# A change to a kernel

A Trainium2 kernel in Tile for eight cores. Each change is traced through the code before it is run; then its result is given, and at the end why.

## The inputs

From the reference program:

~~~python
D_MODEL = 1024
BATCH = 1
SEQ = 1024
DEPTH = 1
CHUNK = 64
Q_BLOCK = 128
PLE_DIM = 256
DEEPNORM_ALPHA = (2 * DEPTH) ** 0.25
DEEPNORM_BETA = (8 * DEPTH) ** -0.25
LN_EPS = 1e-5
RMS_EPS = 1e-6
MIX_WIDTH = D_MODEL
HEAD_DIM = 64
POOL_WIDTH = MIX_WIDTH // 4
POOL_GROUPS = 4
POOL_GROUP_DIM = POOL_WIDTH // POOL_GROUPS
POOL_WINDOWS = (2, 4, 8, 16)
SSD_WIDTH = 3 * MIX_WIDTH // 8
SSD_HEADS = SSD_WIDTH // HEAD_DIM
SSD_GROUPS = 2
SSD_STATE = 128
SSD_CONV = 4
SSD_XBC_WIDTH = SSD_WIDTH + 2 * SSD_GROUPS * SSD_STATE
SB_WIDTH = MIX_WIDTH - POOL_WIDTH - SSD_WIDTH
SB_HEADS = SB_WIDTH // HEAD_DIM
COL_POOL = 0
COL_Z = COL_POOL + POOL_WIDTH
COL_XBC = COL_Z + SSD_WIDTH
COL_DT = COL_XBC + SSD_XBC_WIDTH
COL_Q = COL_DT + SSD_HEADS
COL_K = COL_Q + SB_WIDTH
COL_V = COL_K + SB_WIDTH
IN_COLS = COL_V + SB_WIDTH
D_FF = ((8 * D_MODEL // 3 + 255) // 256) * 256
FFN_CONV = 3
kernel_name = 'hybrid_pool_ssd_stickbreak_deepnorm_trunk'
~~~

The reference program's inputs, by name, type and shape, before any split over the cores:

~~~text
x: bfloat16 [1, 1024, 1024]
p: bfloat16 [1, 1, 1024, 256]
w_in: bfloat16 [1, 1024, 2694]
pool_w: bfloat16 [1, 4, 64, 64]
pool_scale: bfloat16 [1, 256]
ssd_conv_w: bfloat16 [1, 4, 896]
ssd_conv_b: bfloat16 [1, 896]
ssd_dt_bias: bfloat16 [1, 6]
ssd_a_log: bfloat16 [1, 6]
ssd_d: bfloat16 [1, 6]
ssd_norm_w: bfloat16 [1, 384]
w_out: bfloat16 [1, 1024, 1024]
ln1_g: bfloat16 [1, 1024]
ln1_b: bfloat16 [1, 1024]
ffn_w_up: bfloat16 [1, 1024, 5632]
ffn_conv_w: bfloat16 [1, 3, 5632]
ffn_conv_b: bfloat16 [1, 5632]
ffn_w_down: bfloat16 [1, 2816, 1024]
ln2_g: bfloat16 [1, 1024]
ln2_b: bfloat16 [1, 1024]
ple_w_gate: bfloat16 [1, 1024, 1024]
ple_w_proj: bfloat16 [1, 256, 1024]
~~~

## The kernel

This version passes the check below. Parts that the changes do not touch are left out, as marked.

~~~python
from contextlib import ExitStack
import concourse.bass as bass
import concourse.tile as tile
from concourse import mybir
from concourse.libnrt import CoreAddress, get_dma_mask_from_physical, logical_to_physical_core_id
BF = mybir.dt.bfloat16
F32 = mybir.dt.float32
ACT = mybir.ActivationFunctionType
OP = mybir.AluOpType
GROUPS = [list(range(8))]
ALPHA = 2.0 ** 0.25
NEG = -1.0e30
DEP = mybir.DependencyInfo(mybir.DependencyClass.Sync, mybir.DependencyReason.DATA)
_DUMP = ()
def input_shard_spec():
    return {}
def kernel(tc, ins, outs):
    nc = tc.nc
    es = ExitStack()
    ds = bass.ds
    pid_s = nc.sync.partition_id()
    pid_v = nc.vector.partition_id()
    pid_a = nc.scalar.partition_id()
    cst = es.enter_context(tc.sbuf_pool(name="cst", bufs=1))
    wts = es.enter_context(tc.sbuf_pool(name="wts", bufs=1))
    dmp = [0]
    def dump(name, ap, parts=128):
# ... lines 28 to 32 left out
        t = cst.tile([128, 1024], BF, name="dump")
        nc.vector.memset(t[:], 0.0)
        dst = t[0:parts, 0:n]
# ... lines 36 to 41 left out
        dmp[0] += 1
    def exchange(out_ap, in_ap, repeat=None, rearrange=None, stream=None):
        with tc.collective(replica_groups=GROUPS, shared_outs=[out_ap], sems=1, stream=stream) as cc:
            inc = cc.remote_dma_broadcast_einops(
                out_ap, in_ap, remote_sem=cc.sems[0], repeat=repeat, rearrange=rearrange)
            cc.wait_inc(cc.sems[0], inc, acquire=[out_ap])
    def after(inst, *earlier):
        for e in earlier:
            tc.add_manual_dep(inst.ins, e.ins.name, DEP, reason="load order")
    pre = []
    def load(out, in_, *gates, depth=4):
        d = nc.sync.dma_start(out=out, in_=in_)
        after(d, *gates)
        if len(pre) >= depth:
            after(d, pre[-depth])
        pre.append(d)
        return d
    x = ins["x"][0]
    win = ins["w_in"][0].rearrange("(k p) c -> p k c", p=128)
    xkv = cst.tile([128, 1024], BF, name="xkv")
    xtok = cst.tile([128, 1024], BF, name="xtok")
    xhal = cst.tile([32, 1024], BF, name="xhal")
    ms = ExitStack()
    ET = mybir.EngineType
# ... lines 66 to 70 left out
    wxa = wip.tile([128, 8, 512], BF, name="wxa")
    wxb = wip.tile([128, 8, 384], BF, name="wxb")
    wdt = wip.tile([128, 8, 6], BF, name="wdt")
    wk = wip.tile([128, 8, 384], BF, name="wk")
    wv = wip.tile([128, 8, 384], BF, name="wv")
    wq = wip.tile([128, 8, 384], BF, name="wq")
    wp = wip.tile([128, 8, 256], BF, name="wp")
    dg = wip.tile([128, 28, 128], BF, name="dg", tag="dgz")
    prmc = cst.tile([28, 128], BF, name="prmc")
    prm = cst.tile([21, 128], BF, name="prm")
    cbr = mxp.tile([128, 896], BF, name="cbr")
    nc.vector.memset(cbr[:], 0.0)
    hp = cst.tile([128, 3, 6], BF, name="hp")
    pwb = cst.tile([128, 2, 128], BF, name="pwb")
    rows = lambda h: h[:].flatten().rearrange("(t p) -> t p", p=128)
    mhalf = cst.tile([128, 2], F32, name="mhalf")
    nc.vector.memset(mhalf[:], -0.5)
    warm = cst.tile([128, 2], F32, name="warm")
    nc.scalar.activation(warm[:], mhalf[:], ACT.Softplus)
    nc.scalar.dma_start(out=xhal[0:16, :], in_=x[ds((pid_a * 64 + 1008) % 1024, 16), :])
    nc.scalar.dma_start(out=xhal[16:32, :], in_=x[ds(pid_a * 64 + 496, 16), :])
    nc.scalar.dma_start(out=prmc[:], in_=rows(ins["ssd_conv_w"]))
    for i, n in enumerate(("ssd_dt_bias", "ssd_a_log")):
        nc.scalar.dma_start(out=hp[:, i, :], in_=ins[n][0].partition_broadcast(128))
    nc.scalar.dma_start(out=cbr[0:1, :], in_=ins["ssd_conv_b"][0:1, :])
    nc.scalar.dma_start(out=wdt[:], in_=win[:, :, 1536:1542])
    nc.sync.dma_start(out=wxa[:, 0:4, :], in_=win[:, 0:4, 640:1152])
# ... lines 98 to 105 left out
    nc.sync.dma_start(out=wp[:], in_=win[:, :, 0:256])
    nc.sync.dma_start(out=hp[:, 2, :], in_=ins["ssd_d"][0].partition_broadcast(128))
    nc.sync.dma_start(out=prm[0:2, :], in_=rows(ins["pool_scale"]))
    nc.sync.dma_start(out=prm[2:5, :], in_=rows(ins["ssd_norm_w"]))
    nc.sync.dma_start(out=prm[5:13, :], in_=rows(ins["ln1_g"]))
    nc.sync.dma_start(out=prm[13:21, :], in_=rows(ins["ln1_b"]))
    wrm = mxp.tile([128, 512], BF, name="wrm")
    nc.vector.memset(wrm[:], 0.0)
    ident = cst.tile([128, 128], BF, name="ident")
    nc.gpsimd.memset(ident[:], 1.0)
    nc.gpsimd.affine_select(out=ident[:], in_=ident[:], compare_op=OP.is_equal, fill=0.0,
                            base=0, pattern=[[-1, 128]], channel_multiplier=1)
    nones = cst.tile([128, 128], BF, name="nones")
    nc.vector.memset(nones[:], -1.0)
    ones = cst.tile([128, 128], F32, name="ones")
    nc.vector.memset(ones[:], 1.0)
    ahi = 1.1875
    al = cst.tile([128, 2, 128], BF, name="al")
    for i, v in enumerate((ahi, ALPHA - ahi)):
        nc.gpsimd.tensor_scalar(al[:, i, :], ident[:], v, None, OP.mult)
    idh = cst.tile([128, 128], BF, name="idh")
    nc.gpsimd.tensor_scalar(idh[:], ident[:], 0.5, None, OP.mult)
    hrow = cst.tile([128, 128], BF, name="hrow")
    nc.vector.memset(hrow[:], 0.5)
    blk = cst.tile([128, 2], F32, name="blk")
# ... lines 131 to 133 left out
    nzt = cst.tile([128, 8], F32, name="nzt")
    nc.vector.memset(nzt[:], 1.0)
    nc.vector.memset(nzt[:, 0:1], 0.0)
    nz = cst.tile([128, 1], F32, name="nz")
    nc.vector.tensor_copy(nz[:], nzt[:, ds(pid_v, 1)])
    iz = cst.tile([128, 1], F32, name="iz")
    nc.vector.tensor_scalar(iz[:], nz[:], -1.0, 1.0, OP.mult, OP.add)
    qz = mxp.tile([128, 3, 2, 128], BF, name="qz")
    nc.vector.memset(qz[0:64, :, 1, :], 0.0)
    nc.vector.memset(qz[64:128, :, 0, :], 0.0)
    hsend = mxp.tile([128, 8, 2, 48], BF, name="hsend")
    nc.vector.memset(hsend[:, 0, 0, :], 0.0)
    acc3 = mxp.tile([128, 768], BF, name="acc3")
    accv = acc3[:].rearrange("p (h c) -> p h c", c=128)
    nc.vector.memset(accv[:, :, 0:64], 0.0)
    m1 = cst.tile([128, 128], F32, name="m1")
    nc.gpsimd.affine_select(out=m1[:], in_=ones[:], compare_op=OP.is_gt, fill=0.0,
                            base=0, pattern=[[-1, 128]], channel_multiplier=1)
    nc.gpsimd.memset(m1[64:128, 0:64], 0.0)
    m2 = cst.tile([128, 128], F32, name="m2")
    nc.gpsimd.affine_select(out=m2[:], in_=ones[:], compare_op=OP.is_ge, fill=0.0,
                            base=0, pattern=[[1, 128]], channel_multiplier=-1)
    nc.gpsimd.memset(m2[0:64, 64:128], 0.0)
    ngm = cst.tile([128, 128], BF, name="ngm")
    nc.gpsimd.memset(ngm[:], 0.0)
    nc.gpsimd.affine_select(out=ngm[:], in_=ngm[:], compare_op=OP.is_ge, fill=NEG,
                            base=0, pattern=[[1, 128]], channel_multiplier=-1)
    nc.gpsimd.memset(ngm[0:64, 64:128], NEG)
    wtab = cst.tile([128, 896], BF, name="wtab")
    nc.gpsimd.memset(wtab[:], 0.0)
    nc.gpsimd.affine_select(out=wtab[:], in_=wtab[:], compare_op=OP.is_gt, fill=NEG,
                            base=-384, pattern=[[1, 896]], channel_multiplier=-1)
    ntri = cst.tile([128, 128], BF, name="ntri")
    nc.gpsimd.memset(ntri[:], -1.0)
    nc.gpsimd.affine_select(out=ntri[:], in_=ntri[:], compare_op=OP.is_ge, fill=0.0,
                            base=0, pattern=[[-1, 128]], channel_multiplier=1)
    cnt = cst.tile([128, 2, 64], F32, name="cnt")
    nc.gpsimd.iota(cnt[:], pattern=[[0, 2], [1, 64]], base=1, channel_multiplier=0,
                   allow_small_or_imprecise_dtypes=True)
    nc.gpsimd.memset(pwb[:], 0.0)
    for g in range(4):
        o = 64 * (g % 2)
        nc.sync.dma_start(out=pwb[o:o + 64, g // 2, o:o + 64], in_=ins["pool_w"][0, g])
    psu = es.enter_context(tc.psum_pool(name="psu", bufs=2))
    psm = es.enter_context(tc.psum_pool(name="psm", bufs=3))
    pso = es.enter_context(tc.psum_pool(name="pso", bufs=1))
    def pt(shape, dt=F32, name="m"):
        return psm.tile(shape, dt, name=name, tag="m")
    def spin(n):
        w = psu.tile([128, 512], F32, name="spin", tag="u")
        for i in range(n):
            nc.tensor.matmul(w[:], lhsT=wrm[:, 0:128], rhs=wrm[:], start=True, stop=True)
    spin(8)
    xT = mxp.tile([128, 8, 2, 80], BF, name="xT")
    pab = [pt([128, 4, 2, 64], BF) for i in range(2)]
    for k in range(8):
        nc.tensor.transpose(pab[k // 4][:, k % 4, :, :].rearrange("p b t -> p (b t)"), xtok[:, k * 128:(k + 1) * 128], ident[:])
    p1 = pt([128, 8, 32], BF)
    for k in range(8):
        nc.tensor.transpose(p1[:, k, :], xhal[:, k * 128:(k + 1) * 128], ident[0:32, 0:32])
    xTm = mxp.tile([128, 8, 128], BF, name="xTm")
# ... lines 195 to 203 left out
    pcc = cst.tile([128, 28], F32, name="pcc")
    nc.vector.tensor_copy(pcc[:], pcv[:])
    dg = wip.tile([128, 28, 128], BF, name="dg", tag="dgz")
# ... lines 207 to 216 left out
    u = mxp.tile([128, 7, 2, 67], BF, name="u")
# ... lines 218 to 227 left out
    xkT = mxp.tile([128, 8, 128], BF, name="xkT")
    pxk = [psu.tile([128, 4, 128], BF, name="pxk", tag="u") for i in range(2)]
# ... lines 230 to 236 left out
    dtr = mxp.tile([128, 6], F32, name="dtr")
    nc.vector.tensor_add(dtr[:], pdt[:], hp[:, 0, :])
    dt = mxp.tile([128, 6], F32, name="dt")
    nc.scalar.activation(dt[:], dtr[:], ACT.Softplus)
    ea_log = mxp.tile([128, 6], F32, name="ea_log")
    nc.scalar.activation(ea_log[:], hp[:, 1, :], ACT.Exp)
    adt = mxp.tile([128, 6], F32, name="adt")
    nc.vector.scalar_tensor_tensor(adt[:], dt[:], -1.0, ea_log[:], OP.mult, OP.mult)
    adt2 = mxp.tile([128, 2, 6], F32, name="adt2")
    for b in range(2):
        nc.vector.tensor_scalar(adt2[:, b, :], adt[:], blk[:, b:b + 1], None, OP.mult)
    adtM = mxp.tile([128, 6, 128], F32, name="adtM", tag="adtM")
    nc.gpsimd.tensor_tensor(adtM[:], m2[:].unsqueeze(1).to_broadcast([128, 6, 128]),
                            adt[:].unsqueeze(2).to_broadcast([128, 6, 128]), OP.mult)
    kvE = mxp.tile([128, 8, 768], BF, name="kvE")
    srecv = mxp.tile([128, 8, 108], F32, name="srecv")
    hprev = mxp.tile([128, 8, 2, 48], BF, name="hprev")
    ce = ExitStack()
    cc = ce.enter_context(tc.collective(replica_groups=GROUPS, shared_outs=[kvE[:], srecv[:], hprev[:]], sems=3))
    def send(i, out_ap, in_ap, **kw):
        inc = cc.remote_dma_broadcast_einops(out_ap, in_ap, remote_sem=cc.sems[i], **kw)
        cc.wait_inc(cc.sems[i], inc, acquire=[out_ap])
    kvs = mxp.tile([128, 768], BF, name="kvs")
    pk = pt([128, 3, 128])
# ... lines 261 to 265 left out
    cmask = cst.tile([128, 4, 64], BF, name="cmask")
    for j in range(4):
        nc.vector.tensor_copy(cmask[:, j, :], wtab[:, ds(pid_v * 64 + (384 - 128 * j), 64)])
    inv = cst.tile([128, 2, 2, 64], F32, name="inv")
    for t in range(2):
        for hf in range(2):
# ... lines 272 to 275 left out
    icnt = cst.tile([128, 2, 64], F32, name="icnt")
# ... lines 277 to 289 left out
    dec = mxp.tile([128, 4, 6], F32, name="dec")
    nc.scalar.activation(dec[:], pdd[:], ACT.Exp)
    tot = dec[:, 2:4, :]
    E6 = mxp.tile([128, 6, 128], BF, name="E6")
    G6 = mxp.tile([128, 6, 128], BF, name="G6")
    def block_decays(g):
        pde = psu.tile([128, 3, 128], F32, name="pde", tag="u")
        nc.tensor.matmul(pde[:], lhsT=m1[:], rhs=adtM[:, 3 * g:3 * g + 3, :], start=True, stop=False)
        nc.tensor.matmul(pde[:], lhsT=ident[:], rhs=ngm[:].unsqueeze(1).to_broadcast([128, 3, 128]),
                         start=False, stop=True)
        nc.scalar.activation(E6[:, 3 * g:3 * g + 3, :], pde[:], ACT.Exp)
    th = mxp.tile([128, 7, 128], F32, name="th", tag="th")
    xa = mxp.tile([128, 7, 128], BF, name="xa")
    fl = lambda a: a.rearrange("p t c -> p (t c)")
    pcs = []
    for t0, t1 in ((0, 4), (4, 7)):
        pc_ = psu.tile([128, 4, 128], F32, name="pconv", tag="u")
# ... lines 307 to 330 left out
    xst = mxp.tile([128, 6, 64], BF, name="xst")
    nc.vector.tensor_copy(xst[:].rearrange("p h c -> p (h c)"), ptr[:, 0:3, :].rearrange("p t c -> p (t c)"))
    btok = mxp.tile([128, 2, 128], BF, name="btok")
# ... lines 334 to 336 left out
    u0 = mxp.tile([128, 2, 2, 80], F32, name="u0")
    pu = psu.tile([128, 2, 160], F32, name="pu", tag="u")
# ... lines 339 to 342 left out
    xdt = mxp.tile([128, 6, 64], BF, name="xdt")
    nc.vector.tensor_tensor(xdt[:], xst[:], bch(dt[:]), OP.mult)
    xdd = mxp.tile([128, 6, 64], BF, name="xdd")
    nc.vector.tensor_tensor(xdd[:], xdt[:], bch(dec[:, 0, :]), OP.mult)
    nc.scalar.copy(u0[:], pu[:].rearrange("p t (b c) -> p t b c", b=2))
    ssend = mxp.tile([128, 8, 108], F32, name="ssend")
    nc.gpsimd.tensor_copy(ssend[:, :, 96:108],
                          tot.rearrange("p b h -> p (b h)").unsqueeze(1).to_broadcast([128, 8, 12]))
    xsD = mxp.tile([128, 6, 64], BF, name="xsD")
    def block_states():
        for b in range(2):
            pst = pt([128, 384])
# ... lines 355 to 368 left out
    wz = wip.tile([128, 8, 384], BF, name="wz", tag="dgz")
    load(wz[:, 0:4, :], win[:, 0:4, 256:640], sst)
    load(wz[:, 4:8, :], win[:, 4:8, 256:640], sst)
    wo = wts.tile([128, 8, 1024], BF, name="wo")
# ... lines 373 to 375 left out
    wpj = wts.tile([128, 2, 1024], BF, name="wpj")
    for k in range(2):
        load(wpj[:, k, :], ins["ple_w_proj"][0, k * 128:k * 128 + 128, :])
    ptok = cst.tile([128, 256], BF, name="ptok")
    load(ptok[0:64, :], ins["p"][0, 0][ds(pid_s * 64, 64), :])
    load(ptok[64:128, :], ins["p"][0, 0][ds(pid_s * 64 + 512, 64), :])
    wg = wts.tile([128, 8, 1024], BF, name="wg")
# ... lines 383 to 385 left out
    fprm = cst.tile([8, 352], BF, name="fprm")
# ... lines 387 to 392 left out
    wup = wts.tile([128, 8, 2, 352], BF, name="wup")
# ... lines 394 to 397 left out
    units = [(7, 6), (5, 4), (3,), (2,), (1,), (0,)]
    def scores(ps, u):
        if len(u) == 2:
            for s, kb in enumerate(u):
# ... lines 402 to 420 left out
    s2 = mxp.tile([128, 2, 2, 80], F32, name="s2")
    s4 = mxp.tile([128, 2, 2, 80], F32, name="s4")
    s8 = mxp.tile([128, 2, 80], F32, name="s8")
    s16 = mxp.tile([128, 2, 80], F32, name="s16")
    pw = mxp.tile([128, 2, 2, 64], F32, name="pw")
    pd = mxp.tile([128, 2, 2, 64], BF, name="pd")
# ... lines 427 to 429 left out
    H = lambda L, s: L[:, s * 384:(s + 1) * 384]
# ... lines 431 to 433 left out
    zt = mxp.tile([128, 384], F32, name="zt")
    zg = mxp.tile([128, 384], F32, name="zg")
    pz = pu = None
    for i, un in enumerate(units):
        ps = psu.tile([128, 768], F32, name="ps", tag="u")
        scores(ps, un)
        kept[i] = ps
        L = mxp.tile([128, 768], BF, name="L%d" % i)
        nc.scalar.activation(L[:], ps[:], ACT.Softplus)
        Ls.append(L)
        if i == 1:
            a5 = mxp.tile([128, 384], BF, name="a5")
            nc.vector.tensor_add(a5[:], H(Ls[0], 0), H(Ls[0], 1))
            a4 = mxp.tile([128, 384], BF, name="a4")
# ... lines 448 to 450 left out
            sdec = mxp.tile([128, 6, 8, 16], F32, name="sdec", tag="th")
            ssta = mxp.tile([128, 6, 8, 16], F32, name="ssta", tag="adtM")
            sout = mxp.tile([128, 6, 8, 16], F32, name="sout")
# ... lines 454 to 469 left out
        if 2 <= i < 5:
            nacc = mxp.tile([128, 768], BF, name="acc%d" % (4 - i))
# ... lines 472 to 482 left out
    po = pso.tile([128, 3, 128], F32, name="po", tag="po")
    def seg(ps, a, b, lhsT, rhs_of):
        c = a
        while c < b:
            e = min(b, (c // 512 + 1) * 512)
            nc.tensor.matmul(ps[:, c:e], lhsT=lhsT, rhs=rhs_of(c, e), start=False, stop=True, skip_group_check=True)
            c = e
    def weights(i):
# ... lines 491 to 493 left out
        else:
            ps = psu.tile([128, 768], F32, name="ps", tag="u")
# ... lines 496 to 504 left out
        W = wpool.tile([128, 768], BF, name="W")
        nc.scalar.activation(W[:], ps[:], ACT.Exp)
        return W
    def values(i, W, first, last):
        un = units[i]
        for h in range(6):
            o = 64 * (h % 2)
            vl = lambda kb: kvE[:, kb, 384 + h * 64:384 + h * 64 + 64]
            def mm(c0, c1, kb, rhs):
                nc.tensor.matmul(po[o:o + 64, h // 2, c0:c1], lhsT=vl(kb), rhs=rhs,
                                 start=first and h < 2, stop=last, skip_group_check=True)
# ... lines 516 to 520 left out
    mixT = cst.tile([128, 8, 128], BF, name="mixT")
    y1 = mxp.tile([128, 6, 64], F32, name="y1")
    hg = mxp.tile([128, 384], F32, name="hg")
    sq = mxp.tile([128, 384], F32, name="sq")
    ss = mxp.tile([128, 2], F32, name="ss")
    hgn = mxp.tile([128, 384], BF, name="hgn")
    Wt = {}
    order = [4, 5, 0, 1, 2, 3]
    for n, i in enumerate(order):
        Wt[i] = weights(i)
        if n == 0:
                pprm = pt([128, 21], BF)
                nc.tensor.transpose(pprm[:], prm[:], ident[0:21, 0:21])
                pc = cst.tile([128, 21], F32, name="pc")
# ... lines 535 to 547 left out
        if n == 3:
# ... lines 549 to 558 left out
            for g in range(2):
                nc.scalar.activation(sq[:, g * 192:(g + 1) * 192], hg[:, g * 192:(g + 1) * 192], ACT.Square,
                                     accum_out=ss[:, g:g + 1])
            nc.vector.tensor_scalar(ss[:], ss[:], 1.0 / 192.0, 1e-6, OP.mult, OP.add)
            gp.tensor_tensor(ss[:], ss[:], mhalf[:], OP.pow)
            for g in range(2):
                nc.vector.tensor_scalar(hgn[:, g * 192:(g + 1) * 192], hg[:, g * 192:(g + 1) * 192], ss[:, g:g + 1],
                                        None, OP.mult)
        if n == 4:
            pmx = pt([128, 2, 128])
            for t in range(2):
                nc.tensor.matmul(pmx[:, t, :], lhsT=pwb[:, t, :], rhs=pd[:, t, :, :].rearrange("p b c -> p (b c)"),
                                 start=True, stop=True)
            for t in range(2):
                nc.vector.tensor_scalar(mixT[:, t, :], pmx[:, t, :], pc[:, t:t + 1], None, OP.mult)
        if n == 5:
            pth = pt([128, 3, 128], BF)
            for t in range(3):
                nc.tensor.transpose(pth[:, t, :], hgn[:, t * 128:(t + 1) * 128], ident[:])
            for t in range(3):
                nc.vector.tensor_scalar(mixT[:, 2 + t, :], pth[:, t, :], pc[:, 2 + t:3 + t], None, OP.mult)
        if n >= 1:
            values(order[n - 1], Wt[order[n - 1]], n == 1, False)
    wi.close()
    ltp = es.enter_context(tc.sbuf_pool(name="ltp", bufs=1, side="right", reuse_waits="tile"))
    bc = ltp.tile([128, 2, 1024], BF, name="bc")
    st = cst.tile([128, 2, 6], F32, name="st")
    pwo = [pt([128, 512]) for n in range(2)]
    for n in range(2):
        for i in range(2):
            nc.tensor.matmul(pwo[n][:], lhsT=al[:, i, :], rhs=xtok[:, n * 512:(n + 1) * 512], start=i == 0, stop=False)
    for k in range(5):
        for n in range(2):
            nc.tensor.matmul(pwo[n][:], lhsT=mixT[:, k, :], rhs=wo[:, k, n * 512:(n + 1) * 512], start=False, stop=False)
    values(3, Wt[3], False, True)
    for t in range(3):
        nc.vector.tensor_copy(mixT[:, 5 + t, :], po[:, t, :])
    pT = cst.tile([128, 2, 128], BF, name="pT")
    pp = psu.tile([128, 2, 128], BF, name="pp", tag="u")
    for k in range(2):
        nc.tensor.transpose(pp[:, k, :], ptok[:, k * 128:(k + 1) * 128], ident[:])
    nc.scalar.copy(pT[:], pp[:])
    dump("mixT", mixT[:])
    for n in range(2):
        for k in range(5, 8):
            nc.tensor.matmul(pwo[n][:], lhsT=mixT[:, k, :], rhs=wo[:, k, n * 512:(n + 1) * 512], start=False, stop=k == 7)
        nc.vector.bn_stats(st[:, n, :], pwo[n][:])
    def ln_scale(st):
        mv = cst.tile([128, 2], F32, name="mv")
        nc.vector.bn_aggr(mv[:], st[:].rearrange("p a b -> p (a b)"))
        rs = cst.tile([128, 1], F32, name="rs")
        nc.vector.tensor_scalar(rs[:], mv[:, 1:2], 1e-5, None, OP.add)
        nc.gpsimd.tensor_tensor(rs[:], rs[:], mhalf[:, 0:1], OP.pow)
        return mv, rs
    ppj = psu.tile([128, 1024], F32, name="pf", tag="u")
    for n in range(2):
# ... lines 615 to 617 left out
    p1 = pt([128, 3, 8], BF)
    for t in range(3):
        n = 128 if t < 2 else 96
        nc.tensor.transpose(p1[0:n, t, :], fprm[:, t * 128:t * 128 + n], ident[0:8, 0:8])
    spin(3)
    mv, rs = ln_scale(st)
    xh = cst.tile([128, 1024], BF, name="xh")
    x1s = cst.tile([128, 8, 128], BF, name="x1s")
    xm = [cst.tile([128, 512], F32, name="xm%d" % n) for n in range(2)]
    nmu = cst.tile([128, 1], F32, name="nmu")
    nc.vector.tensor_scalar(nmu[:], mv[:, 0:1], -1.0, None, OP.mult)
    nc.scalar.activation(xm[1][:], pwo[1][:], ACT.Identity, bias=nmu[:])
    nc.vector.tensor_scalar(xm[0][:], pwo[0][:], mv[:, 0:1], None, OP.subtract)
    for q in range(4):
        src = xm[q // 2][:, (q % 2) * 256:(q % 2) * 256 + 256]
        nc.vector.tensor_scalar(xh[:, q * 256:q * 256 + 256], src, rs[:], None, OP.mult)
    fc = cst.tile([128, 3, 8], F32, name="fc")
    nc.vector.tensor_copy(fc[:, 0:2, :], p1[:, 0:2, :])
    nc.vector.tensor_copy(fc[0:96, 2, :], p1[0:96, 2, :])
    for n in range(2):
        for hf in range(2):
            pool, tag = ((psm, "m"), (pso, "po"), (psu, "u"), (psm, "m"))[2 * n + hf]
            pxh = pool.tile([128, 2, 128], BF, name="pxh", tag=tag)
            ks = [4 * n + 2 * hf + i for i in range(2)]
            for i, k in enumerate(ks):
                nc.tensor.transpose(pxh[:, i, :], xh[:, k * 128:(k + 1) * 128], ident[:])
            for i, k in enumerate(ks):
                o, src = x1s[:, k, :], pxh[:, i, :]
                if hf:
                    nc.scalar.activation(o, src, ACT.Identity, bias=pc[:, 13 + k:14 + k], scale=pc[:, 5 + k:6 + k])
                else:
                    nc.vector.tensor_scalar(o, src, pc[:, 5 + k:6 + k], pc[:, 13 + k:14 + k], OP.mult, OP.add)
    pj = cst.tile([128, 1024], BF, name="pj")
    nc.scalar.copy(pj[:], ppj[:])
    ms.close()
    mx.close()
    ms = ExitStack()
    ms.enter_context(tc.manual_schedule(engines={ET.PE, ET.Activation, ET.DVE, ET.Pool}))
    fx = es.enter_context(tc.sbuf_pool(name="fx", bufs=1))
    wdn = [ltp.tile([128, 8, 1024], BF, name="wdn%d" % t) for t in range(2)]
    dsrc = ins["ffn_w_down"][0].rearrange("(r q) c -> r q c", r=8)
    def load_dn(tl, t, *gate):
        n = 128 if t < 2 else 96
        for r in range(0, 8, 2):
            load(tl[0:n, r:r + 2, :], dsrc[r:r + 2, t * 128:t * 128 + n, :].rearrange("r q c -> q r c"),
                 *gate)
    wdn.append(fx.tile([128, 8, 1024], BF, name="wdn2"))
    x1E = fx.tile([128, 2, 8, 4, 128], BF, name="x1E", tag="big")
    with tc.collective(replica_groups=GROUPS, shared_outs=[x1E[:]], sems=2, stream="x1") as cc:
        for b in range(2):
            dst = x1E[:, b].rearrange("p r k c -> p r (k c)")
            inc = cc.remote_dma_broadcast_einops(
                dst, x1s[:, 4 * b:4 * b + 4, :].rearrange("p k c -> p (k c)"), remote_sem=cc.sems[b],
                repeat="R p f -> S p R f")
            cc.wait_inc(cc.sems[b], inc, acquire=[dst])
    x1T = lambda k: x1s[:, k, :]
    sg = fx.tile([128, 1024], F32, name="sg")
    pgt = [pt([128, 512]) for n in range(2)]
    for h in range(2):
        for n in range(2):
            for k in range(4 * h, 4 * h + 4):
                nc.tensor.matmul(pgt[n][:], lhsT=x1T(k), rhs=wg[:, k, n * 512:(n + 1) * 512],
                                 start=k == 0, stop=k == 7)
    for n in range(2):
        nc.scalar.activation(sg[:, n * 512:(n + 1) * 512], pgt[n][:], ACT.Tanh, scale=0.5)
    ple = fx.tile([128, 1024], BF, name="ple")
    nc.vector.scalar_tensor_tensor(ple[:], sg[:], 1.0, pj[:], OP.add, OP.mult)
    pdn = [pt([128, 512]) for n in range(2)]
    for k in range(8):
        for i in range(2):
            nc.tensor.matmul(pdn[k // 4][:, (k % 4) * 128:(k % 4 + 1) * 128], lhsT=x1T(k), rhs=al[:, i, :],
                             start=k % 4 == 0 and i == 0, stop=False, skip_group_check=True)
    cbuf = es.enter_context(tc.sbuf_pool(name="cbuf", bufs=2))
    ffr = []
    mms = []
    def up(pf, g, t, n, ks):
        for b in range(2):
            for k in ks:
                mms.append(nc.tensor.matmul(
                    pf[0:n, b * 512:(b + 1) * 512], lhsT=wup[:, k, g, t * 128:t * 128 + n],
                    rhs=x1E[:, k // 4, :, k % 4, b * 64:(b + 1) * 64], start=k == 0, stop=k == 7))
    for t in range(3):
        n = 128 if t < 2 else 96
        cs = []
        for g in range(2):
            pf = psu.tile([128, 1024], F32, name="pf", tag="u")
            for ks in (range(4), range(4, 8)) if t == 0 and g == 0 else (range(8),):
                up(pf, g, t, n, ks)
            if t == 0 and g == 0:
                for i in range(3):
                    load_dn(wdn[i], i, mms[-1])
                for i, nm in enumerate(("ln2_g", "ln2_b")):
                    load(bc[:, i, :], ins[nm][0].partition_broadcast(128))
            c = cbuf.tile([128, 1024], F32, name="c%d" % g)
            nc.scalar.activation(c[0:n, :], pf[0:n, :], ACT.Identity, bias=fc[0:n, t, 6 + g:7 + g],
                                 scale=fc[0:n, t, 4 + g:5 + g])
            nc.vector.scalar_tensor_tensor(c[0:n, 1:1024], pf[0:n, 0:1023], fc[0:n, t, 2 + g:3 + g], c[0:n, 1:1024],
                                           OP.mult, OP.add)
            nc.vector.scalar_tensor_tensor(c[0:n, 2:1024], pf[0:n, 0:1022], fc[0:n, t, g:g + 1], c[0:n, 2:1024],
                                           OP.mult, OP.add)
            cs.append(c)
        sl = cbuf.tile([128, 1024], F32, name="sl")
        nc.scalar.activation(sl[0:n, :], cs[0][0:n, :], ACT.Silu)
        asd = fx.tile([128, 8, 2, 64], BF, name="asd%d" % t)
        nc.vector.tensor_tensor(asd[0:n].rearrange("p s b c -> p b s c"),
                                sl[0:n, :].rearrange("p (b s c) -> p b s c", b=2, s=8),
                                cs[1][0:n, :].rearrange("p (b s c) -> p b s c", b=2, s=8), OP.mult)
        fr = fx.tile([128, 8, 128], BF, name="ffr%d" % t)
        exchange(fr[0:n], asd[0:n].rearrange("p s b c -> p s (b c)"), rearrange="R p S f -> S p R f",
                 stream="a%d" % t)
        ffr.append(fr)
    for n in range(2):
        nc.tensor.matmul(pdn[n][:], lhsT=idh[:], rhs=ple[:, n * 512:(n + 1) * 512],
                         start=False, stop=False, skip_group_check=True)
    for t in range(3):
        n = 128 if t < 2 else 96
        for hf in range(2):
            for r in range(8):
                w = 512 if t < 2 or hf == 0 else 256
                nc.tensor.matmul(pdn[hf][:, 0:w], lhsT=ffr[t][0:n, r, :],
                                 rhs=wdn[t][0:n, r, hf * 512:hf * 512 + w],
                                 start=False, stop=t == 2 and r == 7, skip_group_check=True)
    for r in range(8):
        nc.tensor.matmul(pdn[1][:, 256:512], lhsT=ffr[2][0:96, r, :], rhs=wdn[2][0:96, r, 768:1024],
                         start=False, stop=r == 7, skip_group_check=True)
    st2 = cst.tile([128, 3, 6], F32, name="st2")
    nc.vector.bn_stats(st2[:, 0, :], pdn[0][:])
    for n in range(2):
        nc.vector.bn_stats(st2[:, 1 + n, :], pdn[1][:, n * 256:n * 256 + 256])
    mv, rs = ln_scale(st2)
    nmr = cst.tile([128, 1], F32, name="nmr2")
    cuts = ((0, 256), (256, 512), (512, 1024))
    fin = [fx.tile([128, b - a], BF, name="fin%d" % n) for n, (a, b) in enumerate(cuts)]
    xo = [fx.tile([128, b - a], F32 if n < 2 else BF, name="xo%d" % n) for n, (a, b) in enumerate(cuts)]
    for n, (a, b) in enumerate(cuts[:2]):
        nc.vector.scalar_tensor_tensor(xo[n][:], pdn[0][:, a:b], mv[:, 0:1], bc[:, 0, a:b], OP.subtract, OP.mult)
    nc.vector.scalar_tensor_tensor(nmr[:], mv[:, 0:1], -1.0, rs[:], OP.mult, OP.mult)
    nc.scalar.activation(xo[2][:], pdn[1][:], ACT.Identity, bias=nmr[:], scale=rs[:])
    for n, (a, b) in enumerate(cuts[:2]):
        nc.vector.scalar_tensor_tensor(fin[n][:], xo[n][:], rs[:], bc[:, 1, a:b], OP.mult, OP.add)
    nc.vector.tensor_mul(fin[2][:], xo[2][:], bc[:, 0, 512:1024])
    nc.vector.tensor_add(fin[2][:], fin[2][:], bc[:, 1, 512:1024])
    finE = [fx.tile([128, 8, b - a], BF, name="finE%d" % n) for n, (a, b) in enumerate(cuts)]
    def store(n, r, src):
        for b, q in enumerate((nc.sync, nc.scalar)):
            dst = outs[0][0, b * 512:(b + 1) * 512, cuts[n][0]:cuts[n][1]].rearrange("(r i) c -> i r c", r=8)
            q.dma_start(out=dst[:, r, :], in_=src[b * 64:b * 64 + 64])
    ms.close()
    with tc.collective(replica_groups=GROUPS, shared_outs=[f[:] for f in finE], sems=3, stream="out") as cc:
        for arm in tc.SwitchCoreId([ET.Pool, ET.SP, ET.Activation], n=128):
            rank = arm.logical % 8
            base = arm.logical - rank
            root = logical_to_physical_core_id(base, arm.node_id_4)
            to = CoreAddress.from_physical(root)
            mask = lambda c: get_dma_mask_from_physical(logical_to_physical_core_id(c, arm.node_id_4), root)
            if rank:
                for n in range(3):
                    cc.remote_dma(finE[n][:, rank, :], fin[n][:], remote_sem=cc.sems[n], pid=to.pnc,
                                  routing_id=to.rid, dma_engine_mask=mask(arm.logical))
            else:
                cc.wait_entry_barrier(synchronizes=[f[:] for f in finE])
                total = sum(bin(mask(base + r)).count("1") for r in range(1, 8))
                for n in range(3):
                    cc.wait_inc(cc.sems[n], total, acquire=[finE[n][:]])
                with tc.manual_schedule(engines={ET.SP, ET.Activation}):
                    store(0, 0, fin[0][:])
                    store(1, 0, fin[1][:])
                    store(2, 0, fin[2][:])
                    store(0, slice(1, 8), finE[0][:, 1:8, :])
                    store(1, slice(1, 8), finE[1][:, 1:8, :])
                    store(2, slice(1, 8), finE[2][:, 1:8, :])
    es.close()
~~~

## The check

Each version is built for the chip and then run in the instruction-level simulator with its race detector on. The run must end, and the outputs must be finite and agree with the reference within bounds. A version can fail by a data race, a semaphore race, a deadlock, NaN or inf, wrong values, a read of memory that it has not written, or a refusal by the build. The simulator fills memory that was never written with NaN and refuses most reads of bytes that still belong to an earlier tile. Tile gives a tile its slot at its first write; tiles of one tag take their slots in the order in which the code first writes them, while other ready work may be reordered; a deadlock over slots is found when the kernel is built.

## Change 1, to the kernel above

~~~diff
--- before.py
+++ after.py
@@ -125,6 +125,8 @@
         nc.gpsimd.tensor_scalar(al[:, i, :], ident[:], v, None, OP.mult)
     idh = cst.tile([128, 128], BF, name="idh")
     nc.gpsimd.tensor_scalar(idh[:], ident[:], 0.5, None, OP.mult)
+    zr = cst.tile([128, 2], BF, name="zr")
+    nc.vector.memset(zr[:], 0.0)
     hrow = cst.tile([128, 128], BF, name="hrow")
     nc.vector.memset(hrow[:], 0.5)
     blk = cst.tile([128, 2], F32, name="blk")
@@ -615,11 +617,17 @@
         for k in range(2):
             nc.tensor.matmul(ppj[:, n * 512:(n + 1) * 512], lhsT=pT[:, k, :], rhs=wpj[:, k, n * 512:(n + 1) * 512],
                              start=k == 0, stop=k == 1)
-    p1 = pt([128, 3, 8], BF)
-    for t in range(3):
-        n = 128 if t < 2 else 96
-        nc.tensor.transpose(p1[0:n, t, :], fprm[:, t * 128:t * 128 + n], ident[0:8, 0:8])
-    spin(3)
+    p1 = pt([128, 2, 8], BF)
+    for t in range(2):
+        nc.tensor.transpose(p1[:, t, :], fprm[:, t * 128:t * 128 + 128], ident[0:8, 0:8])
+    pfx = psu.tile([128, 2, 4], F32, name="pfx", tag="u")
+    for q in range(2):
+        nc.tensor.matmul(pfx[q * 64:q * 64 + 64, 0, :], lhsT=fprm[:, 256:320], rhs=ident[0:8, q:8:2],
+                         start=True, stop=True)
+    for q in range(4):
+        nc.tensor.matmul(pfx[q * 32:q * 32 + 32, 1, :], lhsT=fprm[:, 320:352], rhs=ident[0:8, q % 2:8:2],
+                         start=True, stop=True)
+    spin(2)
     mv, rs = ln_scale(st)
     xh = cst.tile([128, 1024], BF, name="xh")
     x1s = cst.tile([128, 8, 128], BF, name="x1s")
@@ -631,12 +639,9 @@
     for q in range(4):
         src = xm[q // 2][:, (q % 2) * 256:(q % 2) * 256 + 256]
         nc.vector.tensor_scalar(xh[:, q * 256:q * 256 + 256], src, rs[:], None, OP.mult)
-    fc = cst.tile([128, 3, 8], F32, name="fc")
-    nc.vector.tensor_copy(fc[:, 0:2, :], p1[:, 0:2, :])
-    nc.vector.tensor_copy(fc[0:96, 2, :], p1[0:96, 2, :])
     for n in range(2):
         for hf in range(2):
-            pool, tag = ((psm, "m"), (pso, "po"), (psu, "u"), (psm, "m"))[2 * n + hf]
+            pool, tag = ((psm, "m"), (pso, "po"), (psm, "m"), (psm, "m"))[2 * n + hf]
             pxh = pool.tile([128, 2, 128], BF, name="pxh", tag=tag)
             ks = [4 * n + 2 * hf + i for i in range(2)]
             for i, k in enumerate(ks):
@@ -647,6 +652,10 @@
                     nc.scalar.activation(o, src, ACT.Identity, bias=pc[:, 13 + k:14 + k], scale=pc[:, 5 + k:6 + k])
                 else:
                     nc.vector.tensor_scalar(o, src, pc[:, 5 + k:6 + k], pc[:, 13 + k:14 + k], OP.mult, OP.add)
+    fc = cst.tile([128, 2, 8], F32, name="fc")
+    nc.vector.tensor_copy(fc[:], p1[:])
+    fcx = cst.tile([128, 2, 4], F32, name="fcx")
+    nc.vector.tensor_copy(fcx[:], pfx[:])
     pj = cst.tile([128, 1024], BF, name="pj")
     nc.scalar.copy(pj[:], ppj[:])
     ms.close()
@@ -670,6 +679,10 @@
                 dst, x1s[:, 4 * b:4 * b + 4, :].rearrange("p k c -> p (k c)"), remote_sem=cc.sems[b],
                 repeat="R p f -> S p R f")
             cc.wait_inc(cc.sems[b], inc, acquire=[dst])
+    wnx = fx.tile([128, 8, 192], BF, name="wnx")
+    for g in range(2):
+        nc.gpsimd.tensor_copy(wnx[:, :, g * 64:g * 64 + 64], wup[:, :, g, 256:320])
+        nc.gpsimd.tensor_copy(wnx[:, :, 128 + g * 32:160 + g * 32], wup[:, :, g, 320:352])
     x1T = lambda k: x1s[:, k, :]
     sg = fx.tile([128, 1024], F32, name="sg")
     pgt = [pt([128, 512]) for n in range(2)]
@@ -682,88 +695,122 @@
         nc.scalar.activation(sg[:, n * 512:(n + 1) * 512], pgt[n][:], ACT.Tanh, scale=0.5)
     ple = fx.tile([128, 1024], BF, name="ple")
     nc.vector.scalar_tensor_tensor(ple[:], sg[:], 1.0, pj[:], OP.add, OP.mult)
-    pdn = [pt([128, 512]) for n in range(2)]
-    for k in range(8):
-        for i in range(2):
-            nc.tensor.matmul(pdn[k // 4][:, (k % 4) * 128:(k % 4 + 1) * 128], lhsT=x1T(k), rhs=al[:, i, :],
-                             start=k % 4 == 0 and i == 0, stop=False, skip_group_check=True)
+    cuts = ((0, 512), (512, 768), (768, 1024))
+    pdn = [pt([128, b - a]) for a, b in cuts]
+    for n, (a, b) in enumerate(cuts):
+        for k in range(a // 128, b // 128):
+            for i in range(2):
+                nc.tensor.matmul(pdn[n][:, k * 128 - a:k * 128 + 128 - a], lhsT=x1T(k), rhs=al[:, i, :],
+                                 start=k * 128 == a and i == 0, stop=False, skip_group_check=True)
     cbuf = es.enter_context(tc.sbuf_pool(name="cbuf", bufs=2))
     ffr = []
-    mms = []
-    def up(pf, g, t, n, ks):
+    def taps(c, pf, col, w, first):
+        for lag in (1, 2):
+            o = lag if first else 0
+            nc.vector.scalar_tensor_tensor(c[:, o:w], pf[:, col + o - lag:col + w - lag], w1(lag), c[:, o:w], OP.mult, OP.add)
+    def act_send(t, fr, asd, n):
+        exchange(fr[0:n], asd[0:n].rearrange("p s b c -> p s (b c)"), rearrange="R p S f -> S p R f",
+                 stream="a%d" % t)
+    for t in range(3):
+        asd = fx.tile([128, 8, 2, 64], BF, name="asd%d" % t)
+        fr = fx.tile([128, 8, 128], BF, name="ffr%d" % t)
+        ffr.append(fr)
+        if t < 2:
+            cs = []
+            for g in range(2):
+                pf = psu.tile([128, 1024], F32, name="pf", tag="u")
+                for ks in (range(4), range(4, 8)) if t == 0 and g == 0 else (range(8),):
+                    for b in range(2):
+                        for k in ks:
+                            mm = nc.tensor.matmul(
+                                pf[:, b * 512:(b + 1) * 512], lhsT=wup[:, k, g, t * 128:t * 128 + 128],
+                                rhs=x1E[:, k // 4, :, k % 4, b * 64:(b + 1) * 64], start=k == 0, stop=k == 7)
+                if t == 0 and g == 0:
+                    for i in range(3):
+                        load_dn(wdn[i], i, mm)
+                    for i, nm in enumerate(("ln2_g", "ln2_b")):
+                        load(bc[:, i, :], ins[nm][0].partition_broadcast(128))
+                c = cbuf.tile([128, 1024], F32, name="c%d" % g)
+                nc.scalar.activation(c[:], pf[:], ACT.Identity, bias=fc[:, t, 6 + g:7 + g], scale=fc[:, t, 4 + g:5 + g])
+                w1 = lambda lag: fc[:, t, 4 - 2 * lag + g:5 - 2 * lag + g]
+                taps(c, pf, 0, 1024, True)
+                cs.append(c)
+            sl = cbuf.tile([128, 1024], F32, name="sl")
+            nc.scalar.activation(sl[:], cs[0][:], ACT.Silu)
+            nc.vector.tensor_tensor(asd[:].rearrange("p s b c -> p b s c"),
+                                    sl[:].rearrange("p (b s c) -> p b s c", b=2, s=8),
+                                    cs[1][:].rearrange("p (b s c) -> p b s c", b=2, s=8), OP.mult)
+            act_send(t, fr, asd, 128)
+            continue
+        px = psu.tile([128, 1024], F32, name="pf", tag="u")
         for b in range(2):
-            for k in ks:
-                mms.append(nc.tensor.matmul(
-                    pf[0:n, b * 512:(b + 1) * 512], lhsT=wup[:, k, g, t * 128:t * 128 + n],
-                    rhs=x1E[:, k // 4, :, k % 4, b * 64:(b + 1) * 64], start=k == 0, stop=k == 7))
+            for k in range(8):
+                nc.tensor.matmul(px[:, b * 512:(b + 1) * 512], lhsT=wnx[:, k, 0:128],
+                                 rhs=x1E[:, k // 4, :, k % 4, b * 64:(b + 1) * 64], start=k == 0, stop=k == 7)
+        cx = cbuf.tile([128, 1024], F32, name="c0")
+        nc.scalar.activation(cx[:], px[:], ACT.Identity, bias=fcx[:, 0, 3:4], scale=fcx[:, 0, 2:3])
+        w1 = lambda lag: fcx[:, 0, 2 - lag:3 - lag]
+        taps(cx, px, 0, 1024, True)
+        py = psu.tile([128, 1024], F32, name="pf", tag="u")
+        for k in range(8):
+            for b in range(2):
+                nc.tensor.matmul(py[b * 64:b * 64 + 64, 512:1024], lhsT=wnx[:, k, 128:192],
+                                 rhs=x1E[:, k // 4, :, k % 4, b * 64:(b + 1) * 64], start=k == 0, stop=k == 7)
+        for k in range(8):
+            for b in range(2):
+                nc.tensor.matmul(py[b * 64:b * 64 + 64, 510:512], lhsT=wnx[:, k, 128:192],
+                                 rhs=x1E[:, k // 4, 7, k % 4, 62:64] if b else zr[:], start=k == 0, stop=k == 7)
+        cy = cbuf.tile([128, 1024], F32, name="c1")
+        nc.scalar.activation(cy[:, 0:512], py[:, 512:1024], ACT.Identity, bias=fcx[:, 1, 3:4], scale=fcx[:, 1, 2:3])
+        w1 = lambda lag: fcx[:, 1, 2 - lag:3 - lag]
+        taps(cy, py, 512, 512, False)
+        sl = cbuf.tile([128, 1024], F32, name="sl")
+        nc.scalar.activation(sl[64:128, :], cx[0:64, :], ACT.Silu)
+        sy = fx.tile([128, 512], F32, name="sy")
+        for b in range(2):
+            nc.scalar.activation(sy[b * 64 + 32:b * 64 + 64, :], cy[b * 64:b * 64 + 32, 0:512], ACT.Silu)
+        nc.vector.tensor_tensor(asd[0:64].rearrange("p s b c -> p b s c"),
+                                sl[64:128, :].rearrange("p (b s c) -> p b s c", b=2, s=8),
+                                cx[64:128, :].rearrange("p (b s c) -> p b s c", b=2, s=8), OP.mult)
+        for b in range(2):
+            q = slice(b * 64 + 32, b * 64 + 64)
+            nc.vector.tensor_tensor(asd[64:96, :, b, :], sy[q, :].rearrange("p (s c) -> p s c", s=8),
+                                    cy[q, 0:512].rearrange("p (s c) -> p s c", s=8), OP.mult)
+        act_send(t, fr, asd, 96)
+    for n, (a, b) in enumerate(cuts):
+        nc.tensor.matmul(pdn[n][:], lhsT=idh[:], rhs=ple[:, a:b], start=False, stop=False, skip_group_check=True)
+    st2 = cst.tile([128, 3, 6], F32, name="st2")
     for t in range(3):
         n = 128 if t < 2 else 96
-        cs = []
-        for g in range(2):
-            pf = psu.tile([128, 1024], F32, name="pf", tag="u")
-            for ks in (range(4), range(4, 8)) if t == 0 and g == 0 else (range(8),):
-                up(pf, g, t, n, ks)
-            if t == 0 and g == 0:
-                for i in range(3):
-                    load_dn(wdn[i], i, mms[-1])
-                for i, nm in enumerate(("ln2_g", "ln2_b")):
-                    load(bc[:, i, :], ins[nm][0].partition_broadcast(128))
-            c = cbuf.tile([128, 1024], F32, name="c%d" % g)
-            nc.scalar.activation(c[0:n, :], pf[0:n, :], ACT.Identity, bias=fc[0:n, t, 6 + g:7 + g],
-                                 scale=fc[0:n, t, 4 + g:5 + g])
-            nc.vector.scalar_tensor_tensor(c[0:n, 1:1024], pf[0:n, 0:1023], fc[0:n, t, 2 + g:3 + g], c[0:n, 1:1024],
-                                           OP.mult, OP.add)
-            nc.vector.scalar_tensor_tensor(c[0:n, 2:1024], pf[0:n, 0:1022], fc[0:n, t, g:g + 1], c[0:n, 2:1024],
-                                           OP.mult, OP.add)
-            cs.append(c)
-        sl = cbuf.tile([128, 1024], F32, name="sl")
-        nc.scalar.activation(sl[0:n, :], cs[0][0:n, :], ACT.Silu)
-        asd = fx.tile([128, 8, 2, 64], BF, name="asd%d" % t)
-        nc.vector.tensor_tensor(asd[0:n].rearrange("p s b c -> p b s c"),
-                                sl[0:n, :].rearrange("p (b s c) -> p b s c", b=2, s=8),
-                                cs[1][0:n, :].rearrange("p (b s c) -> p b s c", b=2, s=8), OP.mult)
-        fr = fx.tile([128, 8, 128], BF, name="ffr%d" % t)
-        exchange(fr[0:n], asd[0:n].rearrange("p s b c -> p s (b c)"), rearrange="R p S f -> S p R f",
-                 stream="a%d" % t)
-        ffr.append(fr)
-    for n in range(2):
-        nc.tensor.matmul(pdn[n][:], lhsT=idh[:], rhs=ple[:, n * 512:(n + 1) * 512],
-                         start=False, stop=False, skip_group_check=True)
-    for t in range(3):
-        n = 128 if t < 2 else 96
-        for hf in range(2):
+        for m, (a, b) in enumerate(cuts):
             for r in range(8):
-                w = 512 if t < 2 or hf == 0 else 256
-                nc.tensor.matmul(pdn[hf][:, 0:w], lhsT=ffr[t][0:n, r, :],
-                                 rhs=wdn[t][0:n, r, hf * 512:hf * 512 + w],
+                nc.tensor.matmul(pdn[m][:], lhsT=ffr[t][0:n, r, :], rhs=wdn[t][0:n, r, a:b],
                                  start=False, stop=t == 2 and r == 7, skip_group_check=True)
-    for r in range(8):
-        nc.tensor.matmul(pdn[1][:, 256:512], lhsT=ffr[2][0:96, r, :], rhs=wdn[2][0:96, r, 768:1024],
-                         start=False, stop=r == 7, skip_group_check=True)
-    st2 = cst.tile([128, 3, 6], F32, name="st2")
-    nc.vector.bn_stats(st2[:, 0, :], pdn[0][:])
-    for n in range(2):
-        nc.vector.bn_stats(st2[:, 1 + n, :], pdn[1][:, n * 256:n * 256 + 256])
+            if t == 2:
+                nc.vector.bn_stats(st2[:, m, :], pdn[m][:])
     mv, rs = ln_scale(st2)
     nmr = cst.tile([128, 1], F32, name="nmr2")
-    cuts = ((0, 256), (256, 512), (512, 1024))
-    fin = [fx.tile([128, b - a], BF, name="fin%d" % n) for n, (a, b) in enumerate(cuts)]
-    xo = [fx.tile([128, b - a], F32 if n < 2 else BF, name="xo%d" % n) for n, (a, b) in enumerate(cuts)]
-    for n, (a, b) in enumerate(cuts[:2]):
-        nc.vector.scalar_tensor_tensor(xo[n][:], pdn[0][:, a:b], mv[:, 0:1], bc[:, 0, a:b], OP.subtract, OP.mult)
+    fin = fx.tile([128, 1024], BF, name="fin")
+    xo = fx.tile([128, 1024], F32, name="xo")
+    xp = fx.tile([128, 512], BF, name="xp")
+    parts = ((0, 256), (256, 512), (512, 1024))
+    for a, b in parts[:2]:
+        nc.vector.scalar_tensor_tensor(xo[:, a:b], pdn[0][:, a:b], mv[:, 0:1], bc[:, 0, a:b], OP.subtract, OP.mult)
     nc.vector.scalar_tensor_tensor(nmr[:], mv[:, 0:1], -1.0, rs[:], OP.mult, OP.mult)
-    nc.scalar.activation(xo[2][:], pdn[1][:], ACT.Identity, bias=nmr[:], scale=rs[:])
-    for n, (a, b) in enumerate(cuts[:2]):
-        nc.vector.scalar_tensor_tensor(fin[n][:], xo[n][:], rs[:], bc[:, 1, a:b], OP.mult, OP.add)
-    nc.vector.tensor_mul(fin[2][:], xo[2][:], bc[:, 0, 512:1024])
-    nc.vector.tensor_add(fin[2][:], fin[2][:], bc[:, 1, 512:1024])
-    finE = [fx.tile([128, 8, b - a], BF, name="finE%d" % n) for n, (a, b) in enumerate(cuts)]
-    def store(n, r, src):
+    for n in range(2):
+        nc.scalar.activation(xp[:, n * 256:n * 256 + 256], pdn[1 + n][:], ACT.Identity, bias=nmr[:], scale=rs[:])
+    for a, b in parts[:2]:
+        nc.vector.scalar_tensor_tensor(fin[:, a:b], xo[:, a:b], rs[:], bc[:, 1, a:b], OP.mult, OP.add)
+    nc.vector.tensor_mul(fin[:, 512:1024], xp[:], bc[:, 0, 512:1024])
+    nc.vector.tensor_add(fin[:, 512:1024], fin[:, 512:1024], bc[:, 1, 512:1024])
+    finE = fx.tile([128, 8, 1024], BF, name="finE", tag="big")
+    fe = [finE[:, :, a:b] for a, b in parts]
+    def store(cs, r, src):
         for b, q in enumerate((nc.sync, nc.scalar)):
-            dst = outs[0][0, b * 512:(b + 1) * 512, cuts[n][0]:cuts[n][1]].rearrange("(r i) c -> i r c", r=8)
+            dst = outs[0][0, b * 512:(b + 1) * 512, cs[0]:cs[1]].rearrange("(r i) c -> i r c", r=8)
             q.dma_start(out=dst[:, r, :], in_=src[b * 64:b * 64 + 64])
     ms.close()
-    with tc.collective(replica_groups=GROUPS, shared_outs=[f[:] for f in finE], sems=3, stream="out") as cc:
+    with tc.collective(replica_groups=GROUPS, shared_outs=[finE[:]], sems=3, stream="out") as cc:
         for arm in tc.SwitchCoreId([ET.Pool, ET.SP, ET.Activation], n=128):
             rank = arm.logical % 8
             base = arm.logical - rank
@@ -772,18 +819,17 @@
             mask = lambda c: get_dma_mask_from_physical(logical_to_physical_core_id(c, arm.node_id_4), root)
             if rank:
                 for n in range(3):
-                    cc.remote_dma(finE[n][:, rank, :], fin[n][:], remote_sem=cc.sems[n], pid=to.pnc,
+                    cc.remote_dma(fe[n][:, rank, :], fin[:, parts[n][0]:parts[n][1]], remote_sem=cc.sems[n], pid=to.pnc,
                                   routing_id=to.rid, dma_engine_mask=mask(arm.logical))
             else:
-                cc.wait_entry_barrier(synchronizes=[f[:] for f in finE])
+                cc.wait_entry_barrier(synchronizes=[finE[:]])
                 total = sum(bin(mask(base + r)).count("1") for r in range(1, 8))
                 for n in range(3):
-                    cc.wait_inc(cc.sems[n], total, acquire=[finE[n][:]])
+                    cc.wait_inc(cc.sems[n], total, acquire=[fe[n]])
                 with tc.manual_schedule(engines={ET.SP, ET.Activation}):
-                    store(0, 0, fin[0][:])
-                    store(1, 0, fin[1][:])
-                    store(2, 0, fin[2][:])
-                    store(0, slice(1, 8), finE[0][:, 1:8, :])
-                    store(1, slice(1, 8), finE[1][:, 1:8, :])
-                    store(2, slice(1, 8), finE[2][:, 1:8, :])
+                    store((0, 512), 0, fin[:, 0:512])
+                    store(parts[0], slice(1, 8), fe[0][:, 1:8, :])
+                    store(parts[2], 0, fin[:, 512:1024])
+                    for n in range(1, 3):
+                        store(parts[n], slice(1, 8), fe[n][:, 1:8, :])
     es.close()
~~~

### Trace

**1. Hunks in order.**
- `zr` [128,2] BF is added in cst and memset to 0 on DVE.
- `p1` shrinks to [128,2,8]. `pfx` [128,2,4] F32 is added on psu tag "u", with six small matmuls. `spin(3)` becomes `spin(2)`.
- The early `fc` copies go. The third `pxh` moves from (psu,"u") to (psm,"m").
- After the pxh loop, `fc` and the new `fcx` are copied on DVE.
- `wnx` [128,8,192] is filled by Pool from `wup`.
- `pdn` becomes three tiles on "m". The FFN loop splits: t<2 as before, t=2 through `px` and `py`. `bn_stats` moves into the loop.
- `fin` and `xo` become single tiles, `xp` is new, and `finE` takes tag "big". The stores are regrouped.

**2. `zr`, `ident` and `pfx` operands.** `rhs=ident[0:8, q:8:2]` selects rows q, q+2, q+4, q+6 of `fprm`. The old indexing used `fc[.., g]`, `2+g`, `4+g` and `6+g`, so entry j is tap j of group g and entry 3 is the bias. Contraction is over 8 partitions on both sides. Outputs start at 0/64 and at 0/32/64/96, and their widths are 64 and 32, so every column tile is legal. Column block 1's `start=True` clears bits of block 0, but not its data, and nothing accumulates there later. The values hold.

**3. Slots of psm "m" (3).** `pwo[0]` and `pwo[1]` hold two and `p1` the third. The first pxh needs a slot, and the two `xm` reads free the pwo slots without needing pxh. The third pxh takes the other. The fourth needs the first pxh's slot, or `p1`'s. The first pxh is read by DVE `tensor_scalar`. `p1` is read by `nc.vector.tensor_copy(fc[:], p1[:])`, which on DVE stands behind only the hf=0 consumers, and neither of those needs the fourth pxh. Either choice of slot makes progress.

**4. Slots of psu "u" (bufs=2).** Tiles by first write:
- `pp`, read by `nc.scalar.copy(pT[:], pp[:])`, which precedes the projection on ACT. Its slot frees early.
- `ppj = psu.tile([128, 1024], F32, name="pf", tag="u")`. Its only reader is `nc.scalar.copy(pj[:], ppj[:])`, after the whole pxh loop.
- `pfx`, new. It takes `pp`'s slot. Its only reader is `nc.vector.tensor_copy(fcx[:], pfx[:])`, also after the loop.
- `spin(2)`: `w = psu.tile([128, 512], F32, name="spin", tag="u")`, first written by `nc.tensor.matmul(w[:], ...)`.

Before the change the sequence was pp, ppj, spin, pxh, and spin fitted in pp's slot. Now ppj and pfx fill both slots when spin's tile asks for one. Can either be freed without spin?

**5. Following the wait.** PE, in code order: pfx matmuls, spin matmuls, then the transposes into `pxh`. The spin matmul needs ppj or pfx released.
- pfx's release needs DVE to reach the `fcx` copy. In code order DVE first runs `o, src = x1s[:, k, :], pxh[:, i, :]` with `nc.vector.tensor_scalar(o, src, ...)` for k=0,1 and 4,5. These need the pxh transposes, which stand behind spin on PE.
- ppj's release needs ACT to reach the `pj` copy, behind its `activation(o, src, ...)` for k=2,3 and 6,7, which need pxh transposes too.

If PE, DVE and ACT keep code order, the cycle closes: spin → slot → fcx copy → x1s tensor_scalar → pxh transpose → spin. The ACT route closes likewise.

**6. Is code order kept here?** `ms = ExitStack()` is created just before omitted lines 66 to 70, and `ET = mybir.EngineType` stands beside it. `ms.close()` comes after the `pj` copy, then `ms` is remade with `tc.manual_schedule(engines={ET.PE, ET.Activation, ET.DVE, ET.Pool})`. The first block's engine set is left out. The pairing makes a manual order over this region very likely, yet it is not printed. Without it on DVE, the `fcx` copy is ready once pfx is done and could be hoisted, which would break the cycle.

**7. FFN for t=2, `px`.** `wnx[:, :, g*64 ...]` gives rows 0:64 group 0 and 64:128 group 1 for channels 256:320. Columns 128+32g carry 320:352. All 192 columns are written by Pool before the matmuls read them. `fcx[:, 0, 3:4]` is the bias, index 2 the current tap, and `2 - lag` gives 1 and 0, matching `4 - 2*lag + g` of the full table. `w1` is rebound before each `taps` call, so late binding finds the right lambda.

**8. `py`.** Columns 512:1024 are bank 1, written at partitions 0:64 for b=0 and 64:128 for b=1. The b groups interleave but lie in different quadrants, so `start` clears only its own. Columns 510:512 lie in bank 0: b=0 gets `zr`, b=1 gets rank 7 offsets 62:64 of the first half, tokens 510 and 511. `taps(cy, py, 512, 512, False)` reads 511:1023 and 510:1022, all written. The arithmetic matches the causal convolution.

**9. Partition moves.** `sl[64:128]` pairs with `cx[64:128]`, and `sy[q]` with `cy[q]`, so the two SBUF inputs share a start quadrant (the Trainium skill, "VectorE: DVE Perf Modes", warns of the opposite). `asd` rows 0:64 and 64:96 are both filled before `act_send` sends 96.

**10. PSUM and sums.** Three `pdn` tiles fit the three "m" slots once `pgt` is read by Tanh. Each first matmul has `k * 128 == a and i == 0`, so starts fall at k=0, 4 and 6, in separate banks. `bn_stats` follows all t=2 terms of its tile.

**11. `finE`.** It takes x1E's slot: 8·1024·2 = 16384 bytes, as is 2·8·4·128·2. `shared_outs=[finE[:]]` is tied to the entry barrier, and x1E's last readers, the py matmuls, precede the activations that feed `fin`. The root writes columns from `fe[n][:, 1:8]` and its own from `fin`, covering every column once. No fault appears here.

**12. Weighing.** The arithmetic and addresses of the new FFN hold. The first fault met is the third claim on a two-slot tag: `spin(2)` after `ppj` and `pfx`, whose releases both stand behind pxh work on DVE and ACT. It would be found while the kernel is built. The doubt is the unprinted engine set of the first manual block. The forecast is a slot deadlock.

Verdict before the run: it deadlocks (chance of passing: 20 in 100).

### Result

The version deadlocked.

~~~text
concourse.bass_interp.DeadlockException: Deadlock detected!
Tile spin_978 (needed by I-979, InstMatmult from kernel.py::187) is waiting for a slot of tag 'u' of pool 'psu' (bufs=2); all of that tag's slots are held by pf_963, pfx_971.
If the tiles on a line above must be live at the same time, raise bufs= for their tag or give some of them another tag.
Core 0, ins I-980, InstMatmult from kernel.py::187 deadlocked waiting for instruction I-979, InstMatmult from kernel.py::187 to start in instruction I-980
Core 0, ins I-999, InstMatmult from kernel.py::648 deadlocked waiting for instruction I-980, InstMatmult from kernel.py::187 to start in instruction I-999
Core 0, ins I-1000, InstMatmult from kernel.py::648 deadlocked waiting for instruction I-999, InstMatmult from kernel.py::648 to start in instruction I-1000
Core 0, ins I-1001, InstTensorScalarPtr from kernel.py::654 deadlocked waiting for instruction I-1000, InstMatmult from kernel.py::648 to complete in instruction I-1001
Core 0, ins I-1001, InstTensorScalarPtr from kernel.py::654 deadlocked waiting for instruction I-999, InstMatmult from kernel.py::648 to complete in instruction I-1001
Core 0, ins I-1002, InstTensorScalarPtr from kernel.py::654 deadlocked waiting for instruction I-1001, InstTensorScalarPtr from kernel.py::654 to start in instruction I-1002
Core 0, ins I-1004, InstMatmult from kernel.py::648 deadlocked waiting for instruction I-1000, InstMatmult from kernel.py::648 to start in instruction I-1004
Core 0, ins I-1006, InstActivation from kernel.py::652 deadlocked waiting for instructi
~~~

## Trying a fix

Steps 4 and 5 found this fault. In the message, spin_978 is the tile of `spin(2)`, needed by I-979; pf_963 is `ppj` and pfx_971 is `pfx`, holding both slots. The transposes I-999 and I-1000 stand behind I-980. Spinning before `pfx` keeps both late copies.

~~~diff
--- before.py
+++ after.py
@@ -621,4 +621,5 @@
     for t in range(2):
         nc.tensor.transpose(p1[:, t, :], fprm[:, t * 128:t * 128 + 128], ident[0:8, 0:8])
+    spin(2)
     pfx = psu.tile([128, 2, 4], F32, name="pfx", tag="u")
     for q in range(2):
@@ -628,5 +629,4 @@
         nc.tensor.matmul(pfx[q * 32:q * 32 + 32, 1, :], lhsT=fprm[:, 320:352], rhs=ident[0:8, q % 2:8:2],
                          start=True, stop=True)
-    spin(2)
     mv, rs = ln_scale(st)
     xh = cst.tile([128, 1024], BF, name="xh")
~~~

The spin tile takes the slot of `pp`, has no reader, and frees it when its matmuls end, so `pfx` follows without any `pxh` work. The next claims on that tag come after both late copies in code order. Tile counts and PSUM space stay the same. The remaining risk is a second fault in the rewritten last FFN block or in the reuse of the `big` slot, though their indices and ordering hold on recount. Chance of passing: 86 in 100.

The patched version passed the check.

The pass confirms that the patch cures the fault: with `spin(2)` moved, the build no longer stops and the outputs agree with the reference. It was not run on a chip. All of change 1 stays, the spin count and both late copies included. It gives up only the spin's place right before the `pxh` transposes, because the six small matmuls now stand between. The feared second fault did not appear.

## Why change 1 failed

The deciding rule is Tile's: a tile gets its slot at its first write, and a tag hands out no more slots than `bufs`, here two. When the last reader of every holder stands behind the waiting tile's own work, no slot comes back.

Before change 1, `ppj` was the only long holder of "u" at this point. The spin tile took the tag's other slot and, having no reader, passed it on to the third `pxh`, while `p1` lay on "m".

On a chip. The build stops while the instructions are being ordered, so no program exists and nothing reaches a chip.

The trace in hindsight. The forecast was right. Step 4 counted the claims against two slots and step 5 closed the cycle through DVE. Step 6 leaned on left-out lines for code order in this region; the message settles it for PE, where I-999 waits for I-980 to start. The ACT route of step 5 is supported by the cut-off line on I-1006, and by pf_963 still holding its slot. Steps 7 to 11, on the new FFN arithmetic and `finE`, were not reached by the failing build; the patched version keeps that code and passes.

To carry over. When a change adds a tile to a tag, list what is live on that tag at each later first write, short-lived spin tiles included. Where all slots are taken, check that the last use of at least one holder comes, on its in-order engine, before any work that depends on the tile waiting for the slot.
